# A change to a kernel

A Trainium2 kernel in raw Bass. Each change is traced through the code before it is run; then its result is given, and at the end why.

## The inputs

From the reference program:

~~~python
D_MODEL = 1024
BATCH = 1
SEQ = 1024
DEPTH = 1
HEAD_DIM = 64
H_GROUP = D_MODEL // 128
W_GROUP = H_GROUP * HEAD_DIM
N_GROUPS = 3
D_MIX = N_GROUPS * W_GROUP
D_IN = N_GROUPS * 4 * W_GROUP + H_GROUP
CHUNK = 64
N_LEFT_CHUNKS = 8
BAND = (N_LEFT_CHUNKS + 1) * CHUNK
REL_CLIP = 128
Q_BLOCK = 128
EPS = 1e-6
kernel_name = "hymba_style_sb_chunk_fox_hybrid"
_drawn_inputs = setup_inputs
def setup_inputs(seed: int = 0) -> dict:
    key = jax.random.key(seed)
    ks = jax.random.split(key, 10)
    f32 = jnp.float32
    x = jax.random.normal(ks[0], (BATCH, SEQ, D_MODEL), f32)
    norm_g = 1.0 + 0.02 * jax.random.normal(ks[1], (DEPTH, D_MODEL), f32)
    w_in = jax.random.normal(ks[2], (DEPTH, D_MODEL, D_IN), f32) * D_MODEL ** -0.5
    b_forget = 3.0 + 0.5 * jax.random.normal(ks[3], (DEPTH, H_GROUP), f32)
    q_norm_ch = 1.0 + 0.02 * jax.random.normal(ks[4], (DEPTH, HEAD_DIM), f32)
    k_norm_ch = 1.0 + 0.02 * jax.random.normal(ks[5], (DEPTH, HEAD_DIM), f32)
    q_norm_fox = 1.0 + 0.02 * jax.random.normal(ks[6], (DEPTH, HEAD_DIM), f32)
    k_norm_fox = 1.0 + 0.02 * jax.random.normal(ks[7], (DEPTH, HEAD_DIM), f32)
    rel_bias = 0.5 * jax.random.normal(ks[8], (DEPTH, H_GROUP, 2 * REL_CLIP + 1), f32)
    w_out = jax.random.normal(ks[9], (DEPTH, D_MIX, D_MODEL), f32) * D_MIX ** -0.5
    return {"x": x, "norm_g": norm_g, "w_in": w_in, "b_forget": b_forget,
            "q_norm_ch": q_norm_ch, "k_norm_ch": k_norm_ch,
            "q_norm_fox": q_norm_fox, "k_norm_fox": k_norm_fox,
            "rel_bias": rel_bias, "w_out": w_out}
def setup_inputs(seed=0):
    import zlib
    import numpy as np
    out = dict(_drawn_inputs(seed))
    spreads = {}
    factors = {'norm_g': 6.671,
     'q_norm_ch': 8.0,
     'k_norm_ch': 8.0,
     'q_norm_fox': 8.0,
     'k_norm_fox': 8.0,
     'rel_bias': 3.834}
    for name, (base, spread) in spreads.items():
        noise = np.random.default_rng([zlib.crc32(name.encode()), seed]).standard_normal(out[name].shape)
        drawn = base * np.exp(spread * noise) if base else spread * noise
        out[name] = __import__('jax').numpy.asarray(drawn.astype(out[name].dtype))
    for name, factor in factors.items():
        out[name] = (out[name] * factor).astype(out[name].dtype)
    return out
~~~

## The kernel

This version passes the check below. Parts that the changes do not touch are left out, as marked.

~~~python
from contextlib import ExitStack
import numpy as np
import concourse.bass as bass
from concourse import mybir
F32 = mybir.dt.float32
F32R = mybir.dt.float32r
ALU = mybir.AluOpType
ACT = mybir.ActivationFunctionType
AX = mybir.AxisListType
P = 128
SEQ = 1024
DM = 1024
HD = 64
HG = 8
WG = HG * HD
NGROUP = 3
DMIX = NGROUP * WG
RELW = 257
CHUNK = 64
WIN = 5
EPS = 1e-6
BIG_NEG = -1e30
# ... lines 23 to 28 stand in the diff
HALF = 512
RING = 3
REVW = P * WIN + P
def group(n):
    return n // (2 * TT * PPG)
# ... lines 34 to 38 left out
def score_parts(n):
    k0, nb = window(n)
    w = nb * P
    if w <= HALF:
        return 0, [(0, k0 * P, max(w, 256))]
    off = 256 if w == 640 else 0
    return off, [(off, k0 * P, HALF - off), (HALF, k0 * P + HALF - off, w + off - HALF)]
def chunks(n):
    nb = window(n)[1]
    return [(c, min(4, nb - c)) for c in range(0, nb, 4)]
# ... lines 49 to 109 stand in the diff
            steps += item
            if n < NB and j + 1 < PAIRS:
                t, k = divmod(done, KT)
                k1 = min(KT, k + UNIT0[r] + (i + 1) * UNITS[r] // len(items) - done)
                rest -= 1
                if k1 > k and rest < 0:
                    steps += [("project", j + 1, t, k, k1)] + ([("raw", j + 1, t)] if k1 == KT else [])
# ... lines 117 to 130 stand in the diff
def turns_of(step):
    if step[0] == "x":
        return 2
    if step[0] == "heads":
        return 1
    if step[0] == "turn":
        return 1
# ... lines 138 to 144 stand in the diff
for _s in PLAN:
    TURN0[_s], HI0[_s] = _t, _h
    _t += turns_of(_s)
    _h += turns_of(_s) if _s[0] != "fold" else 0
VGATE = {s[1:]: i for i, s in enumerate(s for s in PLAN if s[0] == "vgate")}
NORM = {s[1:]: i for i, s in enumerate(s for s in PLAN if s[0] == "norm")}
NORM_A = 2 * PPG
def wchunk(step):
    if step[0] == "weights":
        return step[1] * KT + step[2]
    return PAIRS * KT + 2 * step[2]
def build(nc, x, norm_g, w_in, b_forget, q_norm_ch, k_norm_ch, q_norm_fox, k_norm_fox, rel_bias, w_out, out):
    decay_d = nc.dram_tensor("decay_scratch", (HG, SEQ), F32).ap()
# ... lines 158 to 163 stand in the diff
        def sem(name):
            return ctx.enter_context(nc.semaphore(name))
        big = sb("big", [P, 2 * MT * DM], F32R)
        hT = [big[:, i * KT * SEQ:(i + 1) * KT * SEQ].rearrange("p (k s) -> p k s", k=KT) for i in range(2)]
        w0 = 2 * KT * SEQ
        wpair = [big[:, w0 + i * KT * HALF:w0 + (i + 1) * KT * HALF].rearrange("p (k c) -> p k c", k=KT)
                 for i in range(2)]
        wo = [big[:, i * MT * DM:(i + 1) * MT * DM].rearrange("p (k c) -> p k c", k=MT) for i in range(2)]
        wraw = sb("wraw", [P, 3, HALF])
        raw = sb("raw", [P, TT, HALF])
        stack = sb("stack", [P, 2, 3, SEQ], F32R)
        vst = sb("vst", [P, 2, TT, P], F32R)
        qks = sb("qks", [P, 2, TT, 2, HD])
        gate = sb("gate", [P, 2, TT, HD])
        zbuf = sb("zbuf", [P, 2, SEQ])
        rbuf = sb("rbuf", [P, 2, SEQ + 1])
        bias = sb("bias", [P, 2, SEQ])
        pt = sb("pt", [P, RING, 4, 2, P], F32R)
        mo = sb("mo", [P, 2, TT, HD])
        ident = sb("ident", [P, P])
        identr = sb("identr", [P, P], F32R)
        foldm = sb("foldm", [P, HD])
        mask = sb("mask", [P, 386], F32R)
        ocopy = sb("ocopy", [P, P])
# ... lines 188 to 194 stand in the diff
        bf = sb("bf", [HG, 1])
        psS = ctx.enter_context(nc.psum_tensor("psS", [P, 2, 2 * HALF], F32))
# ... lines 197 to 208 stand in the diff
        s_xn = sem("s_xn")
        s_wld = [sem(f"s_wld{i}") for i in range(3)]
        s_whi = sem("s_whi")
        s_wlo = sem("s_wlo")
        s_turn = sem("s_turn")
        s_hi = sem("s_hi")
        s_evac = sem("s_evac")
        s_proj = sem("s_proj")
        s_wk = sem("s_wk")
        s_raw = sem("s_raw")
# ... lines 219 to 222 left out
        s_qn = sem("s_qn")
        s_vhi = sem("s_vhi")
        s_vlo = sem("s_vlo")
        s_ge = sem("s_ge")
        s_gate = sem("s_gate")
        s_scores = sem("s_scores")
        s_sig = sem("s_sig")
        s_rem = sem("s_rem")
        s_w = sem("s_w")
# ... lines 232 to 238 left out
        s_mo = [sem(f"s_mo{i}") for i in range(4)]
# ... lines 240 to 242 left out
        s_fd = sem("s_fd")
        s_fa = sem("s_fa")
        s_sp = sem("s_sp")
        s_wf = sem("s_wf")
        s_scr = sem("s_scr")
# ... lines 248 to 265 stand in the diff
            return raw[:, 4 * u:4 * u + 4, (4 * s + f) * HD:(4 * s + f + 1) * HD]
        def nslot(n):
            a = 2 * TT * PPG
            return min(n, a), max(0, n - a)
        def last_turn(step):
            return TURN0[step] + turns_of(step)
        def turned(n):
            return last_turn(("turn", n, len(chunks(n)) - 1))
        def bias_loads(n):
            return n // (2 * TT) - PPG + 1
# ... lines 276 to 294 stand in the diff
                    g, jj = divmod(j, PPG)
                    src = w_in[0, k * P:(k + 1) * P, g * 4 * WG:(g + 1) * 4 * WG].rearrange(
                        "p (f c) -> p f c", f=4)[:, :, jj * P:(jj + 1) * P]
                    dst = wraw[:, c % 3, :].rearrange("p (f c) -> p f c", f=4)
                elif c < PAIRS * KT + 2 * MT:
                    k, i = divmod(c - PAIRS * KT, 2)
                    src = w_out[0, k * P:(k + 1) * P, i * HALF:(i + 1) * HALF]
                    dst = wraw[:, c % 3, :]
                else:
                    return
# ... lines 305 to 316 stand in the diff
                    sp.dma_start(gain[HD:P, t + 1:t + 2], k.rearrange("a d -> d a")).then_inc(s_gain, 16)
                sp.dma_start(bf[:, :], b_forget.rearrange("a h -> h a")).then_inc(s_gain, 16)
# ... lines 319 to 328 stand in the diff
                if step[0] == "forget":
                    sp.wait_ge(s_scr, 16)
                    for h in range(HG):
                        sp.dma_start(skew_d[h], rev_d[h:h + 1, :].broadcast_to([P, REVW])).then_inc(s_skew, 16)
                    sp.wait_ge(s_fd, 4)
                    sp.dma_start(decay_d, f_rows[0]).then_inc(s_scr, 16)
# ... lines 335 to 337 left out
                if step[0] == "heads" and step[1] >= PPG and step[3] == 0:
                    _, j, s, _ = step
# ... lines 340 to 342 left out
                    if j > PPG:
                        sp.wait_ge(s_z, nslot((j - 1) * 2 * TT + (s + 1) * TT)[1])
                    head = 2 * (j % PPG) + s
                    if j // PPG == 1:
                        src = bass.AP(skew_d[head].tensor, head * P * REVW + P - 1, [[REVW - 1, P], [1, P * WIN]])
                        sp.dma_start(bias[:, s, 0:P * WIN], src).then_inc(s_bias[s], 16)
                    else:
                        sp.dma_start(bias[:, s, :], decay_d[head:head + 1, :].broadcast_to([P, SEQ])
                                     ).then_inc(s_bias[s], 16)
                if step[0] == "fold" and step[1] % 4 == 3:
                    n = step[1]
                    h, u = n // TT, n % TT // 4
                    sp.wait_ge(s_evac, last_turn(step))
# ... lines 356 to 371 stand in the diff
            nc.gpsimd.memset(foldm[:, :], 0.0).then_inc(s_const, 1)
            nc.gpsimd.memset(bias[:, 0, 0:386], 0.0).then_inc(s_const, 1)
            nc.gpsimd.memset(mhalf[:, :], -0.5).then_inc(s_const, 1)
            nc.gpsimd.memset(rbuf[:, :, SEQ:SEQ + 1], 1.0).then_inc(s_const, 1)
# ... lines 376 to 378 left out
            nc.gpsimd.affine_select(out=foldm[:, :], in_=foldm[:, :], compare_op=ALU.not_equal, fill=0.5,
                                    base=0, pattern=[[-1, HD]], channel_multiplier=1).then_inc(s_const, 1)
            nc.gpsimd.affine_select(out=bias[:, 0, 0:386], in_=bias[:, 0, 0:386], compare_op=ALU.is_gt, fill=BIG_NEG,
                                    base=129, pattern=[[-1, 386]], channel_multiplier=1).then_inc(s_const, 1)
            pool.wait_ge(s_const, 8)
            nc.gpsimd.affine_select(out=foldm[:, :], in_=foldm[:, :], compare_op=ALU.not_equal, fill=0.5,
                                    base=-HD, pattern=[[-1, HD]], channel_multiplier=1).then_inc(s_const, 1)
            for step in PLAN:
# ... lines 387 to 393 stand in the diff
                    pool.wait_ge(s_ss, 2 * (j - PPG) + u + 1)
                    nc.gpsimd.tensor_tensor(rs[:, 16 * u:16 * u + 16], ms[:, 16 * u:16 * u + 16], mhalf[:, 0:16],
                                            ALU.pow).then_inc(s_rs, 1)
                if step[0] == "norm" and step[1] < PPG:
                    _, j, u = step
                    pool.wait_ge(s_raw, TT * j + 4 * u + 4)
                    if j:
                        pool.wait_ge(s_turn, last_turn(("heads", j - 1, 1, u)))
                    nc.gpsimd.tensor_copy(
                        qks[:, :, 4 * u:4 * u + 4, :, :].rearrange("p s t f c -> p t s (f c)"),
                        raw[:, 4 * u:4 * u + 4, :].rearrange("p t (s c) -> p t s c", s=2)[:, :, :, 0:P]).then_inc(s_qc, 1)
                    pool.wait_ge(s_qc, NORM[j, u] + 1)
                if step[0] == "vgate" and step[1] // PPG == 1 and step[3] == 0:
                    _, j, s, u = step
# ... lines 408 to 414 left out
        def _(act):
            act.wait_ge(s_const, 9)
            nc.scalar.activation(identr[:, :], ident[:, :], ACT.Copy).then_inc(s_const, 1)
            nc.scalar.activation(mask[:, :], bias[:, 0, 0:386], ACT.Copy).then_inc(s_const, 1)
            for step in PLAN:
# ... lines 420 to 432 stand in the diff
                        m = TURN0[step] + u
                        act.wait_ge(s_turn, m + 1)
                        nc.scalar.activation(hT[0][:, 4 * u:4 * u + 4, t * P:(t + 1) * P],
                                             psT[:, m % 2, :].rearrange("p (k q) -> p k q", k=4),
                                             ACT.Copy).then_inc(s_hi, 1)
                if kind == "forget":
                    act.wait_ge(s_wf, 16)
                    nc.scalar.activation(wf_hl[0], wf_raw, ACT.Copy).then_inc(s_fa, 1)
                    act.wait_ge(s_fd, 3)
# ... lines 442 to 446 left out
                if kind in ("weights", "wout"):
                    for i in range(1 if kind == "weights" else 2):
                        c = wchunk(step) + i
                        if kind == "weights":
                            dst = by_head(wpair[0][:, step[2], :])
                            src = wraw[:, c % 3, :].rearrange("p (f h c) -> p f h c", f=4, h=2)
                            if step[1]:
                                act.wait_ge(s_wk, KT * (step[1] - 1) + step[2] + 1)
                        else:
                            dst = wo[0][:, step[2], i * HALF:(i + 1) * HALF]
# ... lines 457 to 462 stand in the diff
                    _, j, t = step
                    i = j * TT + t
                    if t < TT - 1:
                        act.wait_ge(s_proj, j * (TT - 1) + t + 1)
                    else:
                        act.wait_ge(s_wk, KT * (j + 1))
                    if t % 4 == 0 and j:
                        act.wait_ge(s_vlo, VGATE[j - 1, 1, t // 4] + 1)
                        act.wait_ge(s_gate, VGATE[j - 1, 1, t // 4] + 1)
                        norms = NORM[j - 1, t // 4] + 1
                        if j <= PPG:
# ... lines 474 to 481 stand in the diff
                    act.wait_ge(s_turn, last_turn(("heads", j - 1, 1, u)))
                    act.wait_ge(s_raw, TT * j + 4 * u + 4)
                    nc.scalar.activation(qks[:, :, 4 * u:4 * u + 4, :, :].rearrange("p s t f c -> p t s (f c)"),
                                         raw[:, 4 * u:4 * u + 4, :].rearrange("p t (s c) -> p t s c", s=2)[:, :, :, 0:P],
                                         ACT.Square).then_inc(s_sq, 1)
                if kind == "heads":
                    _, j, s, u = step
                    g = j // PPG
                    m = TURN0[step]
                    cols = slice(u * HALF, (u + 1) * HALF)
# ... lines 492 to 497 left out
                    nc.scalar.activation(stack[0:HD, s, 0, cols], psT[0:HD, m % 2, :], ACT.Copy,
                                         scale=gain[0:HD, g:g + 1])
# ... lines 500 to 533 left out
                if kind == "values":
                    n = step[1]
                    act.wait_ge(s_pv, CHUNK0[n + 1])
                    nc.scalar.activation(ocopy[:, :], psO[:, 0:P], ACT.Copy).then_inc(s_oc, 1)
                if kind == "turn":
                    _, n, u = step
# ... lines 540 to 542 left out
                    if ci >= RING:
                        act.wait_ge(s_pv, ci - RING + 1)
                    act.wait_ge(s_turn, m + 1)
                    nc.scalar.activation(pt[:, ci % RING, 0:nb, 0, :],
# ... lines 547 to 583 stand in the diff
                        m = TURN0[step] + u
                        dve.wait_ge(s_hi, HI0[step] + u + 1)
                        ks, q = slice(4 * u, 4 * u + 4), slice(t * P, (t + 1) * P)
                        nc.vector.tensor_tensor(hT[1][:, ks, q], psT[:, m % 2, :].rearrange("p (k q) -> p k q", k=4),
                                                hT[0][:, ks, q].bitcast(F32), ALU.subtract).then_inc(s_evac, 1)
                if kind == "forget":
                    dve.wait_ge(s_fa, 1)
                    nc.vector.tensor_tensor(wf_hl[1], wf_raw, wf_hl[0].bitcast(F32), ALU.subtract).then_inc(s_fd, 1)
                    dve.wait_ge(s_f, 1)
                    nc.vector.tensor_scalar(f_rows[1], psS[0:HG, 0, :], bf[:, 0:1], -1.0, ALU.add,
                                            ALU.mult).then_inc(s_fd, 1)
# ... lines 595 to 705 left out
                if kind == "fold":
# ... lines 707 to 719 left out
                    dve.wait_ge(s_turn, m + 1)
                    src = psT[:, m % 2, 0:HD]
                    if group(n):
                        nc.vector.scalar_tensor_tensor(out=mo[:, s, b, :], in0=src, scalar=small[:, n % 4, 3:4],
                                                       in1=gate[:, s, b, :], op0=ALU.mult,
                                                       op1=ALU.mult).then_inc(s_evac, 1)
# ... lines 726 to 748 stand in the diff
            for step in PLAN:
                kind = step[0]
                if kind == "x":
                    t = step[1]
                    pe.wait_ge(s_xn, t + 1)
                    for u in range(2):
                        m = TURN0[step] + u
                        if m >= 2:
# ... lines 757 to 763 stand in the diff
                    pe.wait_ge(s_evac, 2 * TT)
                    for u in range(2):
                        for i, (a, b) in enumerate(((0, 0), (0, 1), (1, 0))):
                            for k in range(KT):
                                ins = nc.tensor.matmul(psS[0:HG, 0, u * HALF:(u + 1) * HALF], wf_hl[a][:, k, :],
                                                       hT[b][:, k, u * HALF:(u + 1) * HALF],
                                                       start=(i == 0 and k == 0), stop=(i == 2 and k == KT - 1))
                    ins.then_inc(s_f, 1)
                if kind == "project":
                    _, j, t, k0, k1 = step
# ... lines 774 to 844 left out
                if kind == "turn":
                    _, n, u = step
# ... lines 847 to 851 left out
                    else:
                        pe.wait_ge(s_w, a)
                    pe.wait_ge(s_evac, m - 1)
                    for i in range(nb):
                        ins = nc.tensor.transpose(psT[:, m % 2, i * P:(i + 1) * P],
                                                  zbuf[:, n % 2, (c + i) * P:(c + i + 1) * P], ident[:, :])
                    ins.then_inc(s_turn, 1)
                if kind == "fold":
                    n = step[1]
                    m = TURN0[step]
                    pe.wait_ge(s_os, n + 1)
                    pe.wait_ge(s_evac, m - 1)
# ... lines 864 to 893 stand in the diff
    import numpy as _np
    import concourse.bacc as _bacc
    from concourse import mybir as _mybir
    from concourse.bass_utils import run_bass_kernel_spmd as _run
    nc = _bacc.Bacc("TRN2", target_bir_lowering=False, num_devices=1)
    arrays, args = {}, []
    for name in _INS:
        a = _np.ascontiguousarray(inputs[name])
        arrays[f"in_{name}_dram"] = a
        args.append(nc.dram_tensor(f"in_{name}_dram", a.shape, _mybir.dt.from_np(a.dtype), kind="ExternalInput").ap())
    args.append(nc.dram_tensor("out_0_dram", (1, SEQ, DM), _mybir.dt.float32, kind="ExternalOutput").ap())
# ... lines 905 to 907 left out
~~~

## The check

Each version is built for the chip and then run in the instruction-level simulator with its race detector on. The run must end, and the outputs must be finite and agree with the reference within bounds. A version can fail by a data race, a semaphore race, a deadlock, NaN or inf, wrong values, a read of memory that it has not written, or a refusal by the build. The simulator fills memory that was never written with NaN and refuses most reads of bytes that still belong to an earlier tile.

## Change 1, to the kernel above

~~~diff
--- before.py
+++ after.py
@@ -23,6 +23,7 @@
 KT = DM // P
 TT = SEQ // P
 MT = DMIX // P
+MF = 8
 PAIRS = NGROUP * HG // 2
 PPG = HG // 2
 NB = PAIRS * 2 * TT
@@ -49,61 +50,74 @@
 CHUNK0 = [0]
 for _n in range(NB):
     CHUNK0.append(CHUNK0[-1] + len(chunks(_n)))
+HEADS_AT = {(0, 1): 1, (1, 0): 3, (1, 1): 5}
+VGATE_AT = {(1, 0): 1, (0, 1): 1, (1, 1): 4}
+NORM_AT = 0
+AHEAD = {"stats": 9, "norm": 10, "heads": 11, "vgate": 11}
 def extras(j, r):
     found = []
-    if r == 0:
-        if j:
-            found.append([("norm", j, 1)])
-        if j + 1 < PAIRS:
-            found.append([("weights", j + 1, KT - 2), ("weights", j + 1, KT - 1)])
-    if r == 1:
-        found += [[("vgate", j, 1, 0)], [("heads", j, 0, 1)], [("vgate", j, 0, 1)]]
-    if r == 3:
-        found.append([("heads", j, 1, 0)])
-    if r == 4:
-        found.append([("vgate", j, 1, 1)])
-    if r == 5:
-        found.append([("heads", j, 1, 1)])
+    if r == NORM_AT and j:
+        found.append([("norm", j, 1)])
+    if r == 0 and j + 1 < PAIRS:
+        found.append([("weights", j + 1, KT - 2), ("weights", j + 1, KT - 1)])
+    found += [[("vgate", j, s, u)] for (s, u), at in VGATE_AT.items() if at == r]
+    found += [[("heads", j, s, u)] for (s, u), at in HEADS_AT.items() if at == r]
     if j + 1 < PAIRS:
-        if r in (9, 15) and j + 1 >= PPG:
+        if r in (AHEAD["stats"], 15) and j + 1 >= PPG:
             found.append([("stats", j + 1, r // 15)])
-        if r == 10:
-            found.append([("norm", j + 1, 0)])
-        if r == 11:
-            found += [[("heads", j + 1, 0, 0)], [("vgate", j + 1, 0, 0)]]
+        for kind in ("norm", "heads", "vgate"):
+            if r == AHEAD[kind]:
+                found.append([(kind, j + 1, 0) if kind == "norm" else (kind, j + 1, 0, 0)])
     if 13 <= r and j + 2 < PAIRS:
         found.append([("weights", j + 2, k) for k in (2 * (r - 13), 2 * (r - 13) + 1)])
-    if r < MT and j + 1 == PAIRS:
-        found.append([("wout", 0, r)])
+    if j + 2 == PAIRS and r == 15:
+        found.append([("wout", 0, 0), ("wout", 0, 1)])
+    if j + 1 == PAIRS and r < 4:
+        found.append([("wout", 0, 2 * r + 2), ("wout", 0, 2 * r + 3)])
+    if j + 1 == PAIRS and r == 1:
+        found.append([("mixed", 0, 0, 0), ("mixed", 0, 0, 1)])
     return found
 def plan():
-    steps = [("square", 0), ("square", 1)]
+    steps = [("square", 0), ("scale", 0), ("square", 1)]
     for t in range(TT):
         steps.append(("x", t))
+        if t == 2:
+            steps.append(("constants",))
+        if t < 4:
+            steps += [("weights", 0, 2 * t), ("weights", 0, 2 * t + 1)]
+        if t + 1 < TT:
+            steps.append(("scale", t + 1))
         if t + 2 < TT:
             steps.append(("square", t + 2))
-        if t < 4:
-            steps += [("weights", 0, 2 * t), ("weights", 0, 2 * t + 1)]
-        if t >= 4:
+        if 1 <= t <= 4:
+            steps.append(("project", 0, 0, 2 * t - 2, 2 * t))
+            if t == 4:
+                steps.append(("raw", 0, 0))
+        elif t > 4:
             steps += [("project", 0, t - 4, 0, KT), ("raw", 0, t - 4)]
     for t in range(4, TT):
+        if t == 4:
+            steps.append(("norm", 0, 0))
         steps += [("project", 0, t, 0, KT), ("raw", 0, t)]
-    steps += [("norm", 0, 0), ("norm", 0, 1), ("heads", 0, 0, 0), ("vgate", 0, 0, 0)]
+        if t == 5:
+            steps.append(("forget", 0))
+        if t == 6:
+            steps += [("heads", 0, 0, 0), ("vgate", 0, 0, 0)]
+    steps.append(("norm", 0, 1))
     steps += [("weights", 1, k) for k in range(KT - 2)]
-    steps.append(("forget", 0))
     for n in range(NB + 3):
         j, r = divmod(n, 2 * TT)
-        items = []
+        kinds = {"S": [], "F": [], "V": [], "T": [], "X": []}
         if n < NB:
-            items.append([("scores", n)])
+            kinds["S"] = [[("scores", n)]]
+            kinds["X"] = extras(j, r)
         if n >= 3:
-            items.append([("fold", n - 3)])
+            kinds["F"] = [[("fold", n - 3)]]
         if 2 <= n < NB + 2:
-            items.append([("values", n - 2)])
+            kinds["V"] = [[("values", n - 2)]]
         if 1 <= n < NB + 1:
-            items += [[("turn", n - 1, u)] for u in range(len(chunks(n - 1)))]
-        if n < NB:
-            items += extras(j, r)
+            kinds["T"] = [[("turn", n - 1, u)] for u in range(len(chunks(n - 1)))]
+        items = [item for kind in ORDER for item in kinds[kind]]
         if r == 0:
             done = rest = 0
         for i, item in enumerate(items):
@@ -117,14 +131,38 @@
                     done += k1 - k
                     if k1 == KT:
                         rest = REST
-    steps.append(("mixed", 0))
+            if n < NB and j + 1 == PAIRS:
+                rest -= 1
+                until = OUT_UNIT0[r] + (i + 1) * OUT_UNITS[r] // len(items)
+                while done < until and rest < 0:
+                    i2, k = divmod(done, MF)
+                    k1 = min(MF, k + until - done)
+                    steps.append(("first", i2, k, k1))
+                    for mark, u in ((4, 0), (10, 1)):
+                        at = 2 * MF * (i2 // 2) + mark
+                        if done < at <= done + k1 - k and i2 // 2 + 1 < TT:
+                            steps.append(("mixed", 0, i2 // 2 + 1, u))
+                    done += k1 - k
+                    if k1 == MF:
+                        steps.append(("part", i2))
+                        rest = REST
+    while done < 2 * TT * MF:
+        i2, k = divmod(done, MF)
+        steps += [("first", i2, k, MF), ("part", i2)]
+        done += MF - k
+    steps += [("wout", 0, MT - 2), ("wout", 0, MT - 1), ("mixed", 1, 0, 0)]
     for t in range(TT):
         if t + 1 < TT:
-            steps.append(("mixed", t + 1))
+            steps.append(("mixed", 1, t + 1, 0))
         steps.append(("out", t))
     return steps
 UNITS = [4, 4, 5, 5, 5, 4, 4, 3, 5, 5, 5, 4, 4, 4, 3, 0]
 REST = 1
+OUT_UNITS = [0, 4, 6, 8, 9, 9, 9, 9, 9, 9, 9, 9, 9, 10, 10, 9]
+OUT_UNIT0 = [sum(OUT_UNITS[:r]) for r in range(2 * TT + 1)]
+assert OUT_UNIT0[-1] == 2 * TT * MF
+XB = 6
+ORDER = "SFVTX"
 UNIT0 = [sum(UNITS[:r]) for r in range(2 * TT + 1)]
 assert UNIT0[-1] == KT * TT
 PLAN = plan()
@@ -138,7 +176,7 @@
     if step[0] == "fold":
         return 1
     if step[0] == "mixed":
-        return MT // 4
+        return 1
     return 0
 TURN0, HI0 = {}, {}
 _t = _h = 0
@@ -158,6 +196,7 @@
     rev_d = nc.dram_tensor("bias_scratch", (HG, REVW), F32).ap()
     skew_d = nc.dram_tensor("skew_scratch", (HG, P, REVW), F32).ap()
     mix_d = nc.dram_tensor("mixed_scratch", (SEQ, DMIX), F32).ap()
+    part_d = nc.dram_tensor("part_scratch", (SEQ, DM), F32).ap()
     with ExitStack() as ctx:
         def sb(name, shape, dt=F32):
             return ctx.enter_context(nc.sbuf_tensor(name, shape, dt))
@@ -188,7 +227,7 @@
         osum = sb("osum", [P, 2, P])
         gain = sb("gain", [P, NGROUP])
         small = sb("small", [P, 4, 4])
-        xs = sb("xs", [P, 2, 2])
+        xs = sb("xs", [P, 4, 2])
         ms = sb("ms", [P, 32])
         rs = sb("rs", [P, 32])
         mhalf = sb("mhalf", [P, 32])
@@ -197,12 +236,18 @@
         psT = ctx.enter_context(nc.psum_tensor("psT", [P, 2, HALF], F32))
         psO = ctx.enter_context(nc.psum_tensor("psO", [P, HALF], F32))
         psP = ctx.enter_context(nc.psum_tensor("psP", [P, HALF], F32))
-        mixin = raw[:, :, :].rearrange("p a b -> p (a b)")
-        mixT = [[stack[:, i, :, :].rearrange("p a b -> p (a b)")[:, q * DMIX:(q + 1) * DMIX] for q in range(2)]
-                for i in range(2)]
+        mixF = [rbuf[:, i, 0:MF * P] for i in range(2)]
+        mixFT = [[big[:, (i * MT + MT - 2) * DM + q * MF * P:(i * MT + MT - 2) * DM + (q + 1) * MF * P]
+                  for i in range(2)] for q in range(2)]
+        piece = [raw[:, i, :] for i in range(4)]
+        mixL = [qks[:, :, :, :, :].rearrange("p s t f c -> p (s t f c)"), zbuf[:, :, :].rearrange("p a b -> p (a b)")]
+        mixLT = [[stack[:, 0, i, q * HALF:(q + 1) * HALF] for i in range(2)] for q in range(2)]
+        total = [raw[:, 4:6, :].rearrange("p a b -> p (a b)"), raw[:, 6:8, :].rearrange("p a b -> p (a b)"),
+                 rbuf[:, 0, 0:SEQ], rbuf[:, 1, 0:SEQ]]
         s_const = sem("s_const")
+        s_gx = sem("s_gx")
         s_gain = sem("s_gain")
-        s_x = [sem(f"s_x{i}") for i in range(4)]
+        s_x = [sem(f"s_x{i}") for i in range(XB)]
         s_xsq = sem("s_xsq")
         s_ms = sem("s_ms")
         s_rs = sem("s_rs")
@@ -248,18 +293,25 @@
         s_skew = sem("s_skew")
         s_rev = sem("s_rev")
         s_revd = sem("s_revd")
-        s_out = [sem("s_out0"), sem("s_out1")]
-        s_mx = [sem("s_mx0"), sem("s_mx1")]
+        s_mxf = [sem("s_mxf0"), sem("s_mxf1")]
+        s_xr = [sem(f"s_xr{i}") for i in range(4)]
+        s_first = sem("s_first")
+        s_half = sem("s_half")
+        s_part = [sem(f"s_part{i}") for i in range(4)]
+        s_mxl = [sem("s_mxl0"), sem("s_mxl1")]
+        s_tot = [sem(f"s_tot{i}") for i in range(4)]
         s_oacc = sem("s_oacc")
         s_res = sem("s_res")
-        s_xr = [sem("s_xr0"), sem("s_xr1")]
+        s_out = [sem(f"s_out{i}") for i in range(4)]
         wf_raw = ocopy[:, 0:KT * HG].rearrange("p (k c) -> p k c", k=KT)
         wf_hl = [pt[:, 0, i, 0, 0:KT * HG].rearrange("p (k c) -> p k c", k=KT) for i in range(2)]
         f_rows = [bias[0:HG, 0, :], bias[0:HG, 1, :], rbuf[0:HG, 0, 0:SEQ], rbuf[0:HG, 1, 0:SEQ]]
         rel_row = osum[0:HG, :, :].rearrange("p a b -> p (a b)")
         rev_row = mo[0:HG, :, :, :].rearrange("p a b c -> p (a b c)")[:, 0:REVW]
         gx = bias[:, 1, :]
-        xt = [raw[:, 2 * i:2 * i + 2, :].rearrange("p a b -> p (a b)") for i in range(4)]
+        xt = [zbuf[:, 0, :], zbuf[:, 1, :], qks[:, 0, :, :, :].rearrange("p t f c -> p (t f c)"),
+              qks[:, 1, :, :, :].rearrange("p t f c -> p (t f c)"), gate[:, :, :, :].rearrange("p s t c -> p (s t c)"),
+              rbuf[:, 1, 0:SEQ]]
         def by_head(w):
             return w.rearrange("p (h f c) -> p f h c", h=2, f=4)
         def part(f, s, u):
@@ -276,19 +328,25 @@
         block = ctx.enter_context(nc.Block())
         @block.sync
         def _(sp):
-            def load_mixed(t):
+            def load_first(t):
                 if t % 4 == 0:
-                    sp.wait_ge(s_mo[t // 2], 16 * PAIRS)
-                    sp.wait_ge(s_mo[t // 2 + 1], 16 * PAIRS)
+                    sp.wait_ge(s_mo[t // 2], 16 * MF)
+                    sp.wait_ge(s_mo[t // 2 + 1], 16 * MF)
                 if t >= 2:
-                    sp.wait_ge(s_turn, last_turn(("mixed", t - 2)))
-                sp.dma_start(mixin[:, (t % 2) * DMIX:(t % 2 + 1) * DMIX],
-                             mix_d[t * P:(t + 1) * P, :]).then_inc(s_mx[t % 2], 16)
-                if t < 2:
-                    sp.wait_ge(s_turn, turned(NB - 2 + t))
-                else:
-                    sp.wait_ge(s_res, t - 1)
-                sp.dma_start(zbuf[:, t % 2, :], x[0, t * P:(t + 1) * P, :]).then_inc(s_xr[t % 2], 16)
+                    sp.wait_ge(s_turn, last_turn(("mixed", 0, t - 2, 1)))
+                sp.dma_start(mixF[t % 2], mix_d[t * P:(t + 1) * P, 0:MF * P]).then_inc(s_mxf[t % 2], 16)
+            def load_residual(i):
+                t, c = divmod(i, 2)
+                if i >= 4:
+                    sp.wait_ge(s_part[i % 4], 16 * (i // 4))
+                sp.dma_start(piece[i % 4], x[0, t * P:(t + 1) * P, c * HALF:(c + 1) * HALF]).then_inc(s_xr[i % 4], 16)
+            def load_last(u):
+                sp.wait_ge(s_mo[2 * u], 16 * PAIRS)
+                sp.wait_ge(s_mo[2 * u + 1], 16 * PAIRS)
+                src = mix_d[u * HALF:(u + 1) * HALF, MF * P:DMIX].rearrange("(t p) c -> p t c", p=P)
+                sp.dma_start(mixL[u].rearrange("p (t c) -> p t c", t=4), src).then_inc(s_mxl[u], 16)
+            def load_total(t):
+                sp.dma_start(total[t % 4], part_d[t * P:(t + 1) * P, :]).then_inc(s_tot[t % 4], 16)
             def load_weights(c):
                 if c < PAIRS * KT:
                     j, k = divmod(c, KT)
@@ -305,12 +363,15 @@
                 if c >= 3:
                     sp.wait_ge(s_wlo, c - 2)
                 sp.dma_start(dst, src).then_inc(s_wld[c % 3], 16)
-            sp.dma_start(xt[0], x[0, 0:P, :]).then_inc(s_x[0], 16)
-            sp.dma_start(gx, norm_g[0:1, :].broadcast_to([P, DM])).then_inc(s_gain, 16)
-            for t in range(1, 4):
-                sp.dma_start(xt[t], x[0, t * P:(t + 1) * P, :]).then_inc(s_x[t], 16)
-            for c in range(3):
-                load_weights(c)
+            def load_x(t):
+                sp.dma_start(xt[t % XB], x[0, t * P:(t + 1) * P, :]).then_inc(s_x[t % XB], 16)
+            load_x(0)
+            sp.dma_start(gx, norm_g[0:1, :].broadcast_to([P, DM])).then_inc(s_gx, 16)
+            load_weights(0)
+            load_weights(1)
+            load_x(1)
+            load_weights(2)
+            load_x(2)
             with nc.allow_non_contiguous_dma(reason="the gains, once"):
                 for t, (q, k) in enumerate(((q_norm_ch, k_norm_ch), (q_norm_fox, k_norm_fox))):
                     sp.dma_start(gain[0:HD, t + 1:t + 2], q.rearrange("a d -> d a")).then_inc(s_gain, 16)
@@ -319,10 +380,11 @@
             sp.dma_start(wf_raw, w_in[0, :, NGROUP * 4 * WG:].rearrange("(k p) c -> p k c", p=P)).then_inc(s_wf, 16)
             sp.dma_start(rel_row, rel_bias[0, :, 1:RELW]).then_inc(s_rev, 16)
             for step in PLAN:
-                if step[0] == "x" and step[1] + 4 < TT:
-                    t = step[1] + 4
-                    sp.wait_ge(s_turn, 2 * (t - 3))
-                    sp.dma_start(xt[t % 4], x[0, t * P:(t + 1) * P, :]).then_inc(s_x[t % 4], 16)
+                if step[0] == "x" and step[1] + 3 < TT:
+                    t = step[1] + 3
+                    if t >= XB:
+                        sp.wait_ge(s_turn, 2 * (t - XB + 1))
+                    load_x(t)
                 if step == ("x", 4):
                     sp.wait_ge(s_revd, 2)
                     sp.dma_start(rev_d, rev_row).then_inc(s_scr, 16)
@@ -356,16 +418,51 @@
                     sp.dma_start(mix_d[u * HALF:(u + 1) * HALF, h * HD:(h + 1) * HD].rearrange("(t p) c -> p t c", p=P),
                                  mo[:, slot(n), 4 * u:4 * u + 4, :]).then_inc(s_mo[2 * u + slot(n)], 16)
                     if n == NB - 5:
-                        for t in range(2):
-                            load_mixed(t)
+                        sp.wait_ge(s_turn, last_turn(("heads", PAIRS - 1, 1, 1)))
+                        load_last(0)
+                    if n == NB - 1:
+                        sp.wait_ge(s_turn, turned(n))
+                        load_last(1)
+                if step == ("mixed", 0, 0, 0):
+                    sp.wait_ge(s_w, 2 * TT * PPG)
+                    load_first(0)
+                    load_first(1)
+                    for k in ((s_vlo, VGATE[PAIRS - 1, 1, 0] + 1), (s_gate, VGATE[PAIRS - 1, 1, 0] + 1),
+                              (s_qn, NORM[PAIRS - 1, 0] - NORM_A + 1)):
+                        sp.wait_ge(*k)
+                    for i in range(4):
+                        load_residual(i)
+                if step[0] == "mixed" and step[1] == 0 and step[3] == 1 and step[2] + 2 < TT:
+                    load_first(step[2] + 2)
+                if step[0] == "part":
+                    i = step[1]
+                    t, c = divmod(i, 2)
+                    sp.wait_ge(s_half, i + 1)
+                    sp.dma_start(part_d[t * P:(t + 1) * P, c * HALF:(c + 1) * HALF],
+                                 piece[i % 4]).then_inc(s_part[i % 4], 16)
+                    if 1 <= i and i + 3 < 2 * TT:
+                        load_residual(i + 3)
+                    if i in (2 * TT - 5, 2 * TT - 1):
+                        if i == 2 * TT - 5:
+                            sp.wait_ge(s_vlo, VGATE[PAIRS - 1, 1, 1] + 1)
+                            sp.wait_ge(s_gate, VGATE[PAIRS - 1, 1, 1] + 1)
+                            sp.wait_ge(s_qn, NORM[PAIRS - 1, 1] - NORM_A + 1)
+                        else:
+                            sp.wait_ge(s_turn, last_turn(("mixed", 0, TT - 1, 1)))
+                        for q in range(4):
+                            sp.wait_ge(s_part[q], 16 * (2 if i == 2 * TT - 5 else 4))
+                        u = 0 if i == 2 * TT - 5 else 2
+                        load_total(u)
+                        load_total(u + 1)
                 if step[0] == "out":
                     t = step[1]
-                    if t + 2 < TT:
-                        load_mixed(t + 2)
                     sp.wait_ge(s_res, t + 1)
-                    sp.dma_start(out[0, t * P:(t + 1) * P, :], rbuf[:, t % 2, 0:SEQ]).then_inc(s_out[t % 2], 16)
+                    sp.dma_start(out[0, t * P:(t + 1) * P, :], total[t % 4]).then_inc(s_out[t % 4], 16)
+                    if t >= 1 and t + 3 < TT:
+                        sp.wait_ge(s_out[(t - 1) % 4], 16)
+                        load_total(t + 3)
             for o in s_out:
-                sp.wait_ge(o, 16 * (TT // 2))
+                sp.wait_ge(o, 16 * (TT // 4))
         @block.gpsimd
         def _(pool):
             nc.gpsimd.memset(ident[:, :], 0.0).then_inc(s_const, 1)
@@ -387,7 +484,7 @@
                 if step[0] == "square":
                     t = step[1]
                     pool.wait_ge(s_ms, t + 1)
-                    nc.gpsimd.tensor_tensor(xs[:, t % 2, 1:2], xs[:, t % 2, 0:1], mhalf[:, 0:1],
+                    nc.gpsimd.tensor_tensor(xs[:, t % 4, 1:2], xs[:, t % 4, 0:1], mhalf[:, 0:1],
                                             ALU.pow).then_inc(s_rs, 1)
                 if step[0] == "stats":
                     _, j, u = step
@@ -420,13 +517,13 @@
                 kind = step[0]
                 if kind == "square":
                     t = step[1]
-                    act.wait_ge(s_x[t % 4], 16 * (t // 4 + 1))
+                    act.wait_ge(s_x[t % XB], 16 * (t // XB + 1))
                     if t:
                         act.wait_ge(s_xsq, t)
-                    if t >= 2:
-                        act.wait_ge(s_xn, t - 1)
-                    nc.scalar.activation(rbuf[:, 0, 0:SEQ], xt[t % 4], ACT.Square,
-                                         accum_out=xs[:, t % 2, 0:1]).then_inc(s_xsq, 1)
+                    if t >= 4:
+                        act.wait_ge(s_xn, t - 3)
+                    nc.scalar.activation(rbuf[:, 0, 0:SEQ], xt[t % XB], ACT.Square,
+                                         accum_out=xs[:, t % 4, 0:1]).then_inc(s_xsq, 1)
                 if kind == "x":
                     t = step[1]
                     for u in range(2):
@@ -457,6 +554,8 @@
                             src = wraw[:, c % 3, :]
                             if step[2] == 0:
                                 act.wait_ge(s_wk, KT * PAIRS)
+                            if step[2] == MT - 2:
+                                act.wait_ge(s_first, 2 * TT)
                         act.wait_ge(s_wld[c % 3], 16 * (c // 3 + 1))
                         nc.scalar.activation(dst, src, ACT.Copy).then_inc(s_whi, 1)
                 if kind == "raw":
@@ -474,8 +573,6 @@
                             act.wait_ge(s_qc, norms)
                         else:
                             act.wait_ge(s_qn, norms - NORM_A)
-                    if j == 0:
-                        act.wait_ge(s_turn, 2 * (t // 2 + 5))
                     nc.scalar.activation(raw[:, t, :], psP[:, :], ACT.Copy).then_inc(s_raw, 1)
                 if kind == "stats":
                     _, j, u = step
@@ -547,37 +644,48 @@
                                          psT[:, m % 2, 0:nb * P].rearrange("p (b q) -> p b q", b=nb),
                                          ACT.Copy).then_inc(s_hi, 1)
                 if kind == "mixed":
-                    t = step[1]
-                    if t == 0:
-                        act.wait_ge(s_scores, NB)
-                    if t >= 2:
-                        act.wait_ge(s_oacc, t - 1)
-                    for u in range(MT // 4):
-                        m = TURN0[step] + u
-                        act.wait_ge(s_turn, m + 1)
-                        nc.scalar.activation(mixT[t % 2][0][:, u * HALF:(u + 1) * HALF], psT[:, m % 2, :],
-                                             ACT.Copy).then_inc(s_hi, 1)
+                    _, h, t, u = step
+                    if h == 0:
+                        dst = mixFT[t % 2][0][:, u * HALF:(u + 1) * HALF]
+                        if t == 0:
+                            act.wait_ge(s_wk, KT * PAIRS)
+                        if t >= 2:
+                            act.wait_ge(s_first, 2 * (t - 1))
+                    else:
+                        dst = mixLT[t % 2][0]
+                        if t == 0:
+                            act.wait_ge(s_scores, NB)
+                        if t >= 2:
+                            act.wait_ge(s_oacc, t - 1)
+                    m = TURN0[step]
+                    act.wait_ge(s_turn, m + 1)
+                    nc.scalar.activation(dst, psT[:, m % 2, :], ACT.Copy).then_inc(s_hi, 1)
         @block.vector
         def _(dve):
-            nc.vector.memset(gain[0:HD, 0:1], HD ** -0.5)
-            nc.vector.memset(gain[HD:P, 0:1], 1.0).then_inc(s_revd, 1)
-            dve.wait_ge(s_gain, 6 * 16)
-            dve.wait_ge(s_revd, 1)
-            nc.vector.tensor_scalar(gain[0:HD, 1:3], gain[0:HD, 1:3], HD ** -0.5, None, ALU.mult).then_inc(s_fd, 1)
-            dve.wait_ge(s_rev, 16)
-            nc.vector.tensor_copy(rev_row[:, 0:HALF], rel_row[:, RELW - 2:RELW - 1].broadcast_to([HG, HALF]))
-            nc.vector.tensor_copy(rev_row[:, HALF:HALF + RELW - 2], rel_row[:, 0:RELW - 2][:, ::-1])
-            nc.vector.memset(rev_row[:, HALF + RELW - 2:REVW], 0.0).then_inc(s_revd, 1)
             for step in PLAN:
                 kind = step[0]
                 if kind == "square":
                     t = step[1]
                     dve.wait_ge(s_xsq, t + 1)
-                    nc.vector.tensor_scalar(xs[:, t % 2, 0:1], xs[:, t % 2, 0:1], 1.0 / DM, EPS, ALU.mult,
+                    nc.vector.tensor_scalar(xs[:, t % 4, 0:1], xs[:, t % 4, 0:1], 1.0 / DM, EPS, ALU.mult,
                                             ALU.add).then_inc(s_ms, 1)
+                if kind == "scale":
+                    t = step[1]
+                    if t == 0:
+                        dve.wait_ge(s_gx, 16)
                     dve.wait_ge(s_rs, t + 1)
-                    nc.vector.scalar_tensor_tensor(out=xt[t % 4], in0=xt[t % 4], scalar=xs[:, t % 2, 1:2], in1=gx,
+                    nc.vector.scalar_tensor_tensor(out=xt[t % XB], in0=xt[t % XB], scalar=xs[:, t % 4, 1:2], in1=gx,
                                                    op0=ALU.mult, op1=ALU.mult).then_inc(s_xn, 1)
+                if kind == "constants":
+                    nc.vector.memset(gain[0:HD, 0:1], HD ** -0.5)
+                    nc.vector.memset(gain[HD:P, 0:1], 1.0).then_inc(s_revd, 1)
+                    dve.wait_ge(s_gain, 5 * 16)
+                    dve.wait_ge(s_revd, 1)
+                    nc.vector.tensor_scalar(gain[0:HD, 1:3], gain[0:HD, 1:3], HD ** -0.5, None, ALU.mult).then_inc(s_fd, 1)
+                    dve.wait_ge(s_rev, 16)
+                    nc.vector.tensor_copy(rev_row[:, 0:HALF], rel_row[:, RELW - 2:RELW - 1].broadcast_to([HG, HALF]))
+                    nc.vector.tensor_copy(rev_row[:, HALF:HALF + RELW - 2], rel_row[:, 0:RELW - 2][:, ::-1])
+                    nc.vector.memset(rev_row[:, HALF + RELW - 2:REVW], 0.0).then_inc(s_revd, 1)
                 if kind == "x":
                     t = step[1]
                     for u in range(2):
@@ -726,23 +834,21 @@
                     else:
                         nc.vector.tensor_tensor(mo[:, s, b, :], src, gate[:, s, b, :], ALU.mult).then_inc(s_evac, 1)
                 if kind == "mixed":
-                    t = step[1]
-                    for u in range(MT // 4):
-                        m = TURN0[step] + u
-                        dve.wait_ge(s_hi, HI0[step] + u + 1)
-                        nc.vector.tensor_tensor(mixT[t % 2][1][:, u * HALF:(u + 1) * HALF], psT[:, m % 2, :],
-                                                mixT[t % 2][0][:, u * HALF:(u + 1) * HALF].bitcast(F32),
-                                                ALU.subtract).then_inc(s_evac, 1)
+                    _, h, t, u = step
+                    hi, lo = (w[:, u * HALF:(u + 1) * HALF] for w in (mixFT if h == 0 else mixLT)[t % 2])
+                    dve.wait_ge(s_hi, HI0[step] + 1)
+                    nc.vector.tensor_tensor(lo, psT[:, TURN0[step] % 2, :], hi.bitcast(F32),
+                                            ALU.subtract).then_inc(s_evac, 1)
+                if kind == "part":
+                    i = step[1]
+                    dve.wait_ge(s_xr[i % 4], 16 * (i // 4 + 1))
+                    dve.wait_ge(s_first, i + 1)
+                    nc.vector.tensor_tensor(piece[i % 4], psP[:, :], piece[i % 4], ALU.add).then_inc(s_half, 1)
                 if kind == "out":
                     t = step[1]
+                    dve.wait_ge(s_tot[t % 4], 16 * (t // 4 + 1))
                     dve.wait_ge(s_oacc, t + 1)
-                    dve.wait_ge(s_xr[t % 2], 16 * (t // 2 + 1))
-                    if t < 2:
-                        dve.wait_ge(s_w, 2 * TT * PPG)
-                    else:
-                        dve.wait_ge(s_out[t % 2], 16 * (t // 2))
-                    nc.vector.tensor_tensor(rbuf[:, t % 2, 0:SEQ], psS[:, t % 2, :], zbuf[:, t % 2, :],
-                                            ALU.add).then_inc(s_res, 1)
+                    nc.vector.tensor_tensor(total[t % 4], psS[:, t % 2, :], total[t % 4], ALU.add).then_inc(s_res, 1)
         @block.tensor
         def _(pe):
             pe.wait_ge(s_const, 11)
@@ -757,7 +863,7 @@
                             pe.wait_ge(s_evac, m - 1)
                         for i in range(4):
                             ins = nc.tensor.transpose(psT[:, m % 2, i * P:(i + 1) * P],
-                                                      xt[t % 4][:, (4 * u + i) * P:(4 * u + i + 1) * P], ident[:, :])
+                                                      xt[t % XB][:, (4 * u + i) * P:(4 * u + i + 1) * P], ident[:, :])
                         ins.then_inc(s_turn, 1)
                 if kind == "forget":
                     pe.wait_ge(s_fd, 2)
@@ -864,30 +970,53 @@
                     nc.tensor.matmul(psT[:, m % 2, 0:HD], osum[:, n % 2, :], foldm[:, :], start=True,
                                      stop=True).then_inc(s_turn, 1)
                 if kind == "mixed":
-                    t = step[1]
-                    pe.wait_ge(s_mx[t % 2], 16 * (t // 2 + 1))
-                    for u in range(MT // 4):
-                        m = TURN0[step] + u
-                        pe.wait_ge(s_evac, m - 1)
-                        for i in range(4):
-                            c = (t % 2) * DMIX + (4 * u + i) * P
-                            ins = nc.tensor.transpose(psT[:, m % 2, i * P:(i + 1) * P], mixin[:, c:c + P], ident[:, :])
-                        ins.then_inc(s_turn, 1)
+                    _, h, t, u = step
+                    m = TURN0[step]
+                    if h == 0:
+                        pe.wait_ge(s_mxf[t % 2], 16 * (t // 2 + 1))
+                        src = mixF[t % 2][:, u * HALF:(u + 1) * HALF]
+                    else:
+                        pe.wait_ge(s_mxl[t // 4], 16)
+                        src = mixL[t // 4][:, (t % 4) * HALF:(t % 4 + 1) * HALF]
+                    pe.wait_ge(s_evac, m - 1)
+                    for i in range(4):
+                        ins = nc.tensor.transpose(psT[:, m % 2, i * P:(i + 1) * P], src[:, i * P:(i + 1) * P],
+                                                  ident[:, :])
+                    ins.then_inc(s_turn, 1)
+                if kind == "first":
+                    _, i, k0, k1 = step
+                    t, c = divmod(i, 2)
+                    if k0 == 0:
+                        pe.wait_ge(s_evac, last_turn(("mixed", 0, t, 1)))
+                        if i == 0:
+                            pe.wait_ge(s_raw, TT * PAIRS)
+                        else:
+                            pe.wait_ge(s_half, i)
+                    for k in range(k0, k1):
+                        if t == 0:
+                            pe.wait_ge(s_wlo, PAIRS * KT + 2 * k + c + 1)
+                        for q, (a, b) in enumerate(((0, 0), (0, 1), (1, 0))):
+                            ins = nc.tensor.matmul(psP[:, :], mixFT[t % 2][a][:, k * P:(k + 1) * P],
+                                                   wo[b][:, k, c * HALF:(c + 1) * HALF],
+                                                   start=(k == 0 and q == 0), stop=(k == MF - 1 and q == 2))
+                    if k1 == MF:
+                        ins.then_inc(s_first, 1)
                 if kind == "out":
                     t = step[1]
-                    pe.wait_ge(s_evac, last_turn(("mixed", t)))
+                    pe.wait_ge(s_evac, last_turn(("mixed", 1, t, 0)))
                     if t == 0:
-                        pe.wait_ge(s_wlo, PAIRS * KT + 2 * MT)
                         pe.wait_ge(s_z, NB - 2 * TT * PPG)
                     if t >= 2:
                         pe.wait_ge(s_res, t - 1)
-                    for c in range(2):
-                        for k in range(MT):
+                    for k in range(MF, MT):
+                        if t == 0:
+                            pe.wait_ge(s_wlo, PAIRS * KT + 2 * k + 2)
+                        cols = slice((k - MF) * P, (k - MF + 1) * P)
+                        for c in range(2):
                             for q, (a, b) in enumerate(((0, 0), (0, 1), (1, 0))):
-                                ins = nc.tensor.matmul(psS[:, t % 2, c * HALF:(c + 1) * HALF],
-                                                       mixT[t % 2][a][:, k * P:(k + 1) * P],
+                                ins = nc.tensor.matmul(psS[:, t % 2, c * HALF:(c + 1) * HALF], mixLT[t % 2][a][:, cols],
                                                        wo[b][:, k, c * HALF:(c + 1) * HALF],
-                                                       start=(k == 0 and q == 0), stop=(k == MT - 1 and q == 2))
+                                                       start=(k == MF and q == 0), stop=(k == MT - 1 and q == 2))
                     ins.then_inc(s_oacc, 1)
 _INS = ["x", "norm_g", "w_in", "b_forget", "q_norm_ch", "k_norm_ch", "q_norm_fox", "k_norm_fox", "rel_bias", "w_out"]
 def kernel(**inputs):
~~~

### Trace

1. Hunks in order.
   - MF = 8 is added.
   - `extras` becomes table-driven. wout(0,0..1) move to pair 10, r=15, and mixed(0,0,*) to pair 11, r=1.
   - `plan` gains scale, constants, first and part steps. norm(0,0), heads(0,0,0), vgate(0,0,0) and forget of pair 0 move earlier.
   - The output projection splits into k<8 (`first`/`part`, bank psP, DRAM part_d) and k≥8 (`out`, psS).
   - A mixed step is now one turn. part_d is new, and xs has 4 slots.
   - New views: mixF (rbuf), mixFT (wo rows 10 and 11 of big), piece (raw 0..3), mixL (qks, zbuf), mixLT (stack), total (raw 4..7, rbuf).
   - New or enlarged semaphores: s_x x6, s_gx, s_mxf, s_xr x4, s_first, s_half, s_part, s_mxl, s_tot, s_out x4.
   - xt becomes 6 buffers in zbuf, qks, gate and rbuf.
   - sync, gpsimd, scalar, vector and tensor streams follow.

2. x prologue. `load_x(t)` at step x t-3 waits `s_turn, 2 * (t - XB + 1)` for t≥6: t=6 waits 2 (x 0 transposed), t=7 waits 4. ACT square t waits `s_x[t % XB], 16 * (t // XB + 1)`, and xs slot reuse waits `s_xn, t - 3`. Scale 0 waits s_gx 16 for gx. The chain square→s_xsq→s_ms→pool→s_rs→scale holds for t=0, t=4 and t=7.

3. Do the new xt homes collide with pair 0's data? norm(0,0) overwrites qks (xt[2], xt[3]) after `pool.wait_ge(s_raw, TT * j + 4 * u + 4)` = 4. raw(0,3) follows project(0,3), which PE runs after x 7, so the PE reads are earlier. vgate(0,0,0) writes gate (xt[4]) from raw tiles 0..3, which exist only after raw(0,3), though its own waits are among lines left out. The removed s_turn wait on raw is no longer needed, since x no longer lives in raw.

4. Constants. Four gain loads plus bf give 80, matching `5 * 16`. s_revd 2 is reached after x 2 on DVE, and sp wants it at x 4, with all feeding DMAs issued before its PLAN loop. s_fd gets 1 from constants and 2 from the wf low part, so PE's wait of 2 at forget holds. The per-k weight waits inside project are left out, so nothing is claimed on them.

5. First pass of the split projection, by buffers. mixFT lies at big columns 10240..12287 and 22528..24575, the old hT[1] and wpair[1]. ACT waits `s_wk, KT * PAIRS` before writing. wout(0,10) reuses them after `act.wait_ge(s_first, 2 * TT)` = 16. piece loads wait s_vlo, s_gate and s_qn of pair 11, u=0. vgate(11,1,0) sits ahead of mixed(0,0,0) in the r=1 list, so sp's wait does not close a cycle.

6. Slot rotation in that pass. Part i=1 loads residual 4 into piece[0] after s_part[0] ≥ 16. Part i=12 loads 15 into piece[3] after s_part[3] ≥ 48. psP is protected by `pe.wait_ge(s_half, i)` before first i, and DVE by `s_first, i + 1`. This is sound if each i occurs exactly once in PLAN.

7. Does each i occur once? The pass in pair 11 advances `done` by OUT_UNITS, whose sum is 128. After the loop, `while done < 2 * TT * MF` should finish a remainder. The loop is `for n in range(NB + 3)` with NB = 12·16 = 192, so it also visits n = 192, 193 and 194. At n = 192, `divmod(192, 16)` gives j=12, r=0, and the unchanged lines `if r == 0:` / `done = rest = 0` run, with no test of n. Both emitting branches need `n < NB`, so `done` stays 0 afterwards.

8. The tail loop therefore starts at done=0 and emits ("first", 0, 0, 8), ("part", 0), ..., ("first", 15, 0, 8), ("part", 15): all sixteen again. In the old code a reset at n=192 was harmless because `done` was not read later. Here PE, DVE and sp run the pieces a second time. The dictionaries TURN0 and HI0 are unaffected, since these steps take 0 turns, so the build has no reason to stop.

9. Do semaphores order the second pass? They compare against first-pass values. With the first pass done, s_first and s_half are at 16 (close to it if a remainder was left).
   - PE, second first 0: s_evac and s_raw are already met. Second first 1 waits `s_half, 1`, already met. PE writes psP for i=0, 1, 2, ... without waiting for DVE.
   - DVE, second part 0: `s_xr[0]` ≥ 16 and `s_first` ≥ 1 are both met. It reads `psP[:, :]` without waiting for the second matmul group.
   PE writes and DVE reads the same psP bank with nothing between them. The Trainium skill's PSUM page says two engines on one bank × quadrant are not arbitrated and raise a collision.

10. Do the intervening fold steps order it? PE's folds at n=192..194 wait on s_evac from DVE, which can order the first pass's last psP read before the second pass. Inside the second pass there are only first and part steps, so no fold or turn separates PE's writes from DVE's reads.

11. Other places in the second pass.
    - sp's second part 0 waits `s_half, 1`, already met, and stores piece[0] to part_d while DVE's second addition to piece[0] is unordered with it.
    - Its `load_residual` waits on s_part are met too, so loads overwrite pieces while DVE's second additions to them are unordered with the loads.
    - At i=11 and i=15 `load_total` is issued again into total[0..3].
    - ACT's wout(0,10) wait `s_first, 2 * TT` no longer covers PE's second reads of mixFT, which now hold tiles 6 and 7. Part 0 would also store wrong sums.

12. Can it hang before that? Every wait in the repeated steps has a threshold that the first pass reaches, or that the repeated steps themselves reach, so no engine is stuck ahead of the overlap. The wrong sums in part_d would be seen only at the final comparison.

13. Weighing. The reset at n=192 duplicates sixteen first/part pairs on every schedule. The earliest consequence is unordered access to psP by PE and DVE, joined by piece, part_d, total and mixFT. Wrong values rank below, since the detector meets the overlap during the run. A complaint over the re-incremented semaphores is possible but less likely. The forecast is a data race.

Verdict before the run: it fails with a data race (chance of passing: 4 in 100).

### Result

The version deadlocked.

~~~text
DeadlockException: Deadlock detected!
simulate(): machine quiescent with 22 timeline(s) still parked — deadlock:
  core 0 I-14837: parked on SemWait { wait: SyncWait { sync_type: semaphore, id: 120, ant_name: Some("s_evac"), wait_mode: sem_ge_imm, wait_value: Some(504), wait_reg: None }, receive_overhead_ns: 12 }
  core 0 I-16448: parked on SemWait { wait: SyncWait { sync_type: semaphore, id: 96, ant_name: Some("barrier_Pool_Activation_PE_DVE_SP_gather"), wait_mode: sem_ge_imm, wait_value: Some(4), wait_reg: None }, receive_overhead_ns: 8 }
  core 0 I-3603: parked on SemWait { wait: SyncWait { sync_type: semaphore, id: 118, ant_name: Some("s_turn"), wait_mode: sem_ge_imm, wait_value: Some(501), wait_reg: None }, receive_overhead_ns: 8 }
  core 0 I-411: parked on SemWait { wait: SyncWait { sync_type: semaphore, id: 117, ant_name: Some("s_wlo"), wait_mode: sem_ge_imm, wait_value: Some(105), wait_reg: None }, receive_overhead_ns: 0 }
  core 0 I-7534: parked on SemWait { wait: SyncWait { sync_type: semaphore, id: 119, ant_name: Some("s_hi"), wait_mode: sem_ge_imm, wait_value: Some(326), wait_reg: None }, receive_overhead_ns: 7 }
[cut]
~~~

## Trying a fix

The cut message shows `s_evac` 504, `s_turn` 501, `s_hi` 326 and `s_wlo` 105. At n=177 the fold has turn 499, `turn` of block 176 has 500, `heads` 501, and `mixed` of tile 0 has 502 and 503. `OUT_UNITS[1]` = 4 over nine items emits `("first", 0, 0, 1)` after the third, ahead of that turn and of `mixed`. PE waits for 504 evacuations that need its own later transposes; ACT waits for turn 501, DVE for high part 326, and sp for DVE's weights. The first unit must follow `mixed`, so r=1 gets no units. The same slip at r=2 puts k=6 ahead of `wout` 6; starting at zero there stops at k=5. Trace steps 7 and 8 hold: the reset at n=192 also needs its test of n.

~~~diff
--- before.py
+++ after.py
@@ -119,5 +119,5 @@
             kinds["T"] = [[("turn", n - 1, u)] for u in range(len(chunks(n - 1)))]
         items = [item for kind in ORDER for item in kinds[kind]]
-        if r == 0:
+        if r == 0 and n < NB:
             done = rest = 0
         for i, item in enumerate(items):
@@ -159,5 +159,5 @@
 UNITS = [4, 4, 5, 5, 5, 4, 4, 3, 5, 5, 5, 4, 4, 4, 3, 0]
 REST = 1
-OUT_UNITS = [0, 4, 6, 8, 9, 9, 9, 9, 9, 9, 9, 9, 9, 10, 10, 9]
+OUT_UNITS = [0, 0, 6, 8, 9, 9, 9, 9, 9, 9, 10, 10, 10, 10, 10, 10]
 OUT_UNIT0 = [sum(OUT_UNITS[:r]) for r in range(2 * TT + 1)]
 assert OUT_UNIT0[-1] == 2 * TT * MF
~~~

The first unit now comes at r=2, behind both `mixed` turns of tile 0. The six units of r=2 use k=0..5, whose `wout` steps end in r=1, and k=6 and 7 come in r=3 behind theirs. The budget still sums to 128, and the tail adds only a remainder, so each piece occurs once. The risk is a race in the late part that the deadlock hid, around the reused buffers or left-out lines; the printed waits there appear complete, so a pass is likely. Chance of passing: 80 in 100.

The patched version passed the check.

The pass confirms that a schedule without units at r=1 ends without deadlock, and that both edits together meet the check; the version was not run on a chip. The message gives counts, which stand one above the last turn's number: ACT's 501 is met by turn 500, that of block 176, and not by `heads`. The absolute turn numbers rest on `window`, which is left out, and the message names no engines; the order of the steps at r=1 is in the printed lines. The patch cures the fault and keeps the split projection. It gives up r=1's overlap, moving four units to r=10, 11, 12 and 15. Neither edit was run alone. The tail loop emits no `mixed` steps, so a much larger remainder would need them there.

## Why change 1 failed

A step may wait only on work that its own engine issues earlier, or on work that needs nothing it issues later. The rule comes from the code: each engine walks `PLAN` in order. Before the change, `plan` put `("mixed", t)` ahead of `("out", t)` by hand, with no quota between them. A chip would hang too: the Trainium skill's overview gives each engine one instruction stream, synchronized only by semaphores.

The reset has its own rule: a counter read after a loop must not be cleared by iterations that do no such work.

The trace in hindsight. Step 12 went wrong: "Every wait in the repeated steps has a threshold that the first pass reaches". It assumed that the first pass runs. Step 6 checked psP and the pieces, and step 5 placed a vgate ahead of mixed. No step placed `("first", 0, 0, 1)` against `("mixed", 0, 0, *)`. `until = OUT_UNIT0[r] + (i + 1) * OUT_UNITS[r] // len(items)` with r=1, together with `ORDER = "SFVTX"`, which puts mixed in the last group, shows it.

Steps 7 and 8 found a separate fault in the code, which the patched version removes with `if r == 0 and n < NB:`. The races of steps 9 to 11 were not reached in the failing run, since the deadlock comes first. Step 13 ranked that later fault first, so its "earliest consequence" and its forecast of a data race were wrong.

To carry over. When work units are spread through a step list by a quota, compute by hand where the first unit falls, and check that nothing on which it waits needs work that its own engine issues later.
